# A change to a kernel

A Trainium2 kernel in raw Bass. Each change is traced through the code before it is run; then its result is given, and at the end why.

## The inputs

From the reference program:

~~~python
D_MODEL = 1024
BATCH = 1
SEQ = 1024
DEPTH = 1
N_META = 16
EPS = 1e-6
N_BRANCH = 4
POOL_WINDOWS = (2, 4, 8, 16)
POOL_GROUP = 64
POOL_W = POOL_GROUP * 4
MLA_HEADS = 8
QK_NOPE = 64
QK_ROPE = 32
V_DIM = 64
Q_RANK = 256
KV_RANK = 128
ROPE_THETA = 10000.0
MLA_W = MLA_HEADS * V_DIM
Q_BLOCK = 128
CONF_W = 256
CONF_K = 31
SC_W = 256
SC_K = 3
IN_SPLITS = (POOL_W, POOL_W,
             Q_RANK, KV_RANK, QK_ROPE, MLA_W,
             2 * CONF_W, CONF_W,
             3 * SC_W, SC_W,
             N_BRANCH * D_MODEL)
IN_W = sum(IN_SPLITS)
N_MEM = 256
D_MIX = D_MODEL
ML_HEADS = 4
ML_DH = D_MIX // 2 // ML_HEADS
ML_W = ML_HEADS * ML_DH
ML_CHUNK = 64
CONV_W = 4
FX_HEADS = 8
FX_DH = (D_MIX - ML_W) // FX_HEADS
FX_W = FX_HEADS * FX_DH
X_HEADS = 4
X_DH = D_MODEL // X_HEADS
D_FF = 4 * D_MODEL
IN_SIZES = (2 * ML_W, ML_W, ML_W, ML_HEADS, ML_HEADS, FX_W, FX_W, FX_W, FX_HEADS)
IN_COLS = 4 * ML_W + 2 * ML_HEADS + 3 * FX_W + FX_HEADS
def setup_inputs(seed=0):
    out = dict(first_inputs(seed))
    for name, value in second_inputs(seed + 1).items():
        if name != "x":
            out[name + "_2"] = value
    return out
def setup_inputs(seed=0):
    import zlib
    import numpy as np
    out = dict(_drawn_inputs(seed))
    spreads = {}
    factors = {'gate_bias': 8.0,
     'q_norm_g': 8.0,
     'kv_norm_g': 8.0,
     'conf_dw_b': 4.3,
     'conf_ln_g': 2.965,
     'conf_ln_b': 7.571,
     'ml_conv_b_2': 8.0,
     'ml_b_i_2': 64.0,
     'ml_b_f_2': 42.072,
     'fx_b_f_2': 34.928,
     'ln_x_2': 6.886,
     'ln_mem_2': 4.911}
    for name, (base, spread) in spreads.items():
        noise = np.random.default_rng([zlib.crc32(name.encode()), seed]).standard_normal(out[name].shape)
        drawn = base * np.exp(spread * noise) if base else spread * noise
        out[name] = __import__('jax').numpy.asarray(drawn.astype(out[name].dtype))
    for name, factor in factors.items():
        out[name] = (out[name] * factor).astype(out[name].dtype)
    return out
~~~

## The kernel

This version passes the check below. Parts that the changes do not touch are left out, as marked.

~~~python
from contextlib import ExitStack, contextmanager
import numpy as np
import concourse.bass as bass
from concourse import mybir
F32 = mybir.dt.float32
F32R = mybir.dt.float32r
ALU = mybir.AluOpType
ACT = mybir.ActivationFunctionType
AX = mybir.AxisListType
ds = bass.ds
P = 128
D = 1024
KT = D // P
S = 1024
ST = S // P
META = 16
L = META + S
HB = 512
# ... lines 19 to 44 left out
FIRST = {}
_n = 0
for _name, _it, _w in SEGMENTS:
    FIRST[_name] = _n
# ... lines 49 to 66 left out
        self.order, self.first = order, first
# ... lines 68 to 74 left out
        self.bank = banks
# ... lines 76 to 88 left out
TILES = (4, 5, 6, 7, 0, 1, 2, 3)
HALVES = {"w_o": 0, "ml_v": 2, "fx_v": 3, "w_out": 4, "w_xo": 6, "ffn": 8}
class Chain:
    def __init__(self, eng, sem):
        self.eng, self.sem, self.n, self.base = eng, sem, 0, 0
# ... lines 94 to 99 left out
        n0 = self.n
# ... lines 101 to 104 left out
def block_kernel(nc, x_d, meta_d, units_d, vecs_d, grows_d, consts_d, rope_d, poolw_d, mem_d, out_d):
# ... lines 106 to 109 left out
    x_t = x_d.rearrange("(t p) d -> p t d", p=P)
# ... lines 111 to 113 left out
    with ctx:
        def sb(name, shape, dt=F32):
            return ctx.enter_context(nc.sbuf_tensor(name, shape, dt))
        def sem(name):
            return ctx.enter_context(nc.semaphore(name))
        A_hi = sb("A_hi", [P, KT, L], F32R)
        A_lo = sb("A_lo", [P, KT, L], F32R)
# ... lines 121 to 124 left out
        ident, neg_future, neg_past, ones = (consts[:, j, :] for j in range(4))
        vecs = sb("vecs", [P, VCOLS])
        pool_w = sb("pool_w", [P, 2, P])
        stat = sb("stat", [P, 96])
# ... lines 129 to 144 left out
        def vec(name, j=0, rows=slice(0, P)):
            c = VEC[name] + j
            return vecs[rows, c:c + 1]
        X = xr("X", 0, [P, ST, D])
# ... lines 149 to 152 left out
        pre_t = norm_temps("pre", 0)
# ... lines 154 to 160 left out
        rope = ar("rope", 57472, [P, L])
# ... lines 162 to 165 left out
        mla_tmp = ar("mla_tmp", 79040, [P, S])
        mla_v = xr("mla_v", 0, [P, 9, P])
        mla_k = xr("mla_k", 4608, [P, 2, L])
        mla_p = xr("mla_p", 12928, [P, 2, L])
        mla_q = xr("mla_q", 21248, [P, 2, S])
        cq_raw = ar("cq_raw", 61632, [P, 2, S])
        ckv_raw = ar("ckv_raw", 70848, [P, L])
        cq_sq = ar("cq_sq", 0, [P, 2, S])
        ckv_sq = ar("ckv_sq", 8192, [P, L])
        diag = ar("diag", 12352, [P, ST, P])
        diag_meta = ar("diag_meta", 16448, [P, META])
# ... lines 177 to 203 left out
        ln1_t = norm_temps("ln1", 41216)
        ml_v = ar("ml_v", 0, [P, ST, 4, P + 1])
        rows = {nm: ar(f"row_{nm}", 16512 + 4096 * j, [P, S]) for j, nm in
# ... lines 207 to 234 left out
        ln2_t = norm_temps("ln2", 0)
        U_hi = ar("U_hi", 0, [P, KT, S], F32R)
        U_lo = ar("U_lo", 32768, [P, KT, S], F32R)
        relu = ar("relu", 65536, [P, 2, S])
        relu2 = ar("relu2", 73728, [P, S])
        lnf_t = norm_temps("lnf", 0)
        ps = ctx.enter_context(nc.psum_tensor("ps", [P, 8, HB], F32))
        def pair(k):
            return ps[:, 2 * k:2 * k + 2, :]
        w_landed = [sem("w_landed0"), sem("w_landed1")]
# ... lines 245 to 251 stand in the diff
        NORM = {"pre": (0, 0), "ln1": (9, 16), "lnmem": (17, 32), "lnx": (19, 48), "ln2": (27, 64)}
        STD = {"pre": 0, "ln1": 9, "lnmem": 17, "lnx": 19, "ln2": 20}
        NORM_END = {"pre": 9, "ln1": 17, "lnmem": 19, "lnx": 27, "ln2": 35}
        st_sq, st_col, st_std, st_diag, st_bc, cq_f, cq_h, cq_l = (sem(f"cq_{k}") for k in
            ("sq", "col", "std", "diag", "bc", "f", "h", "l"))
        kr_ready = sem("kr_ready")
        def asems(tag, more):
            return {k: sem(f"{tag}_{k}") for k in ("projA", "aux", "qk", "negmax", "p", "t", "pt", "pv", "o", "oT", "res",
                                                   "out") + more}
        s_mla, s_fx = asems("mla", ("proj", "projV", "hi")), asems("fx", ())
        cz, cln_f, cln_m, cln_sq, cln_col, cln_std, cln_diag, cln_bc, cln_n, cln_s, cln_f2, cln_hi, cln_lo = (
            sem(f"conf_{k}") for k in ("z", "conv", "mean", "sq", "col", "std", "diag", "bc", "norm", "silu", "prod", "hi", "lo"))
        g_sig, g_mul = sem("gate_sig"), sem("gate_mul")
        GATED = {"mla": 0, "conf": KT, "sc": 2 * KT, "pool": 3 * KT}
        sc_f, sc_h, sc_l = sem("sc_f"), sem("sc_h"), sem("sc_l")
        pl_p, pl_mm, pl_f, pl_h, pl_l = (sem(f"pool_{k}") for k in ("p", "mm", "f", "h", "l"))
        sp_hi, sp_lo = sem("split_hi"), sem("split_lo")
        SPLIT = {"m": 0, "mix": KT, "xo": 2 * KT}
        x_moved = sem("x_moved")
        y_sq, y_cp, y_std, post_g_in, x_new = sem("y_sq"), sem("y_cp"), sem("y_std"), sem("post_g_in"), sem("x_new")
        y_new = sem("y_new")
        sw = {k: sem(f"sweep_{k}") for k in ("ml_v", "fx_v", "w_out", "w_xo", "ffn")}
        bank_done = sem("bank_done")
        r_f, r_ln, r_u, r_m, r_tr, r_tc, r_em, rows_out = (sem(f"rows_{k}") for k in
            ("f", "ln", "u", "m", "tr", "tc", "em", "out"))
        ml = {k: sem(f"ml_{k}") for k in ("negm", "z", "conv", "qk", "sc", "mask", "decay", "pT", "num", "h1", "sq", "ss", "std",
                                          "h2", "hT", "out", "osig")}
        mem_in = sem("mem_in")
        xa = {k: sem(f"xa_{k}") for k in ("k", "v", "q", "sc", "nm", "p", "pn", "t", "pt", "vh", "o", "out")}
        ff = {k: sem(f"ff_{k}") for k in ("relu", "sq", "hi", "lo")}
        lf_std, lf_out, lf_st, lf_g = sem("lnf_std"), sem("lnf_out"), [sem("lnf_store0"), sem("lnf_store1")], sem("lnf_g")
        block = ctx.enter_context(nc.Block())
        @block.sync
        def _(sp):
            def load(n, slot, width, landed_from=None, n_static=None):
                sp.dma_start(w_raw[:, slot, 0:width], units_d[ds(n, 1), :, 0:width].rearrange("a p c -> (a p) c")
                             if not isinstance(n, int) else units_d[n, :, 0:width]).then_inc(w_landed[slot], 16)
            for name, iterations, widths in SEGMENTS:
                n0 = FIRST[name]
                if iterations == 1:
                    for u, width in enumerate(widths):
                        if n0 + u >= 2:
                            sp.wait_ge(w_lo_ready, n0 + u - 1)
                        load(n0 + u, (n0 + u) % 2, width)
                else:
                    with sp.Fori(0, iterations) as i:
                        for u, width in enumerate(widths):
                            sp.wait_ge(w_lo_ready, i * len(widths) + (n0 + u - 1))
# ... lines 300 to 306 left out
        def _(pool):
            def low(n, slot):
                pool.wait_ge(w_hi_ready, n + 1)
                nc.gpsimd.tensor_tensor(w_lo[:, slot, :], w_raw[:, slot, :], w_hi[:, slot, :].bitcast(F32),
                                        ALU.subtract).then_inc(w_lo_ready, 1)
# ... lines 312 to 319 left out
                    low(b - 1, 0)
            split = FIRST["ml_if"] + 2
            lows(0, split)
            for o, t in enumerate(TILES):
                pool.wait_ge(y_new, o + 1)
                nc.gpsimd.tensor_tensor(X[:, t, :], X[:, t, :], Y[:, t, :], ALU.add).then_inc(x_new, 1)
# ... lines 326 to 339 stand in the diff
            def unit(n, slot, k, meta_bank=None):
                pe.wait_ge(w_lo_ready, n + 1)
                outs = halves(k)
                if meta_bank is not None:
                    outs = outs + [(ps[:, meta_bank, 0:META], slice(0, META))]
                passes(outs, slot, 0, range(KT), P, A_hi, A_lo).then_inc(unit_done, 1)
            def transposes(src, out_of, count):
                last = None
                for j in range(count):
                    last = nc.tensor.transpose(out_of(j), src(j), ident)
                return last
            def norm(name, xn, tiles, pairs=(0, 1), free=None, between=None):
                s, (c0, _) = s_norm, NORM[name]
                for o in range(tiles):
                    if free is not None and o < 2:
                        free(o)
                    pe.wait_ge(s["xn"], c0 + o + 1)
                    if o >= 2:
                        pe.wait_ge(s["lo"], c0 + o - 1)
                    transposes(lambda j: xn[:, o % 2, j * P:(j + 1) * P],
# ... lines 360 to 367 stand in the diff
                    pe.wait_ge(s_norm["lo"], c0 + 4)
                    for u in range(units):
                        if o == 4:
# ... lines 371 to 383 stand in the diff
                for o, t in enumerate(tiles):
                    if kp == 0 and free is not None:
                        free(o)
                    tok = slice(off + t * P, off + (t + 1) * P)
                    for j in range(2):
                        k = 2 * kp + j
                        for q, (v, w) in enumerate(((hi, w_hi), (hi, w_lo), (lo, w_hi))):
                            last = nc.tensor.matmul(ps[:, bank + t, :], v[:, k, tok], w[:, slot, j * HB:(j + 1) * HB],
                                                    start=(k == 0 and q == 0), stop=(k == KT - 1 and q == 2))
# ... lines 393 to 437 stand in the diff
                    hh, qb, n, _, _ = steps.of(st)
                    head_ready(st)
                    prev = steps.before(st)
                    if prev is not None:
                        pe.wait_ge(s["p"], i * 16 + (prev + 1))
                    c = 0
                    while c < n:
                        w = min(HB, n - c)
                        last = nc.tensor.matmul(ps[:, steps.bank[st % ST] + c // HB, 0:w], q[0:rows, hh, qb * P:(qb + 1) * P],
                                                k[0:rows, hh, c:c + w], start=True, stop=True)
# ... lines 448 to 489 left out
            def turn_output(i, s, bank, o_sb):
                pe.wait_ge(s["o"], i * 2 + 2)
                for b in range(ST):
                    last = nc.tensor.transpose(ps[:, bank + b // 4, (b % 4) * P:(b % 4 + 1) * P], o_sb[:, b, :], ident)
                last.then_inc(s["oT"], 1)
            n0 = FIRST["mla_heads"]
            with pe.Fori(0, 4) as i:
                n = i * 2 + n0
                s = s_mla
                slot = n0 % 2
                pe.wait_ge(w_lo_ready, n + 1)
# ... lines 501 to 506 stand in the diff
                    out = ps[0:META, 7, 0:P] if b == 0 else ps[:, 5 + (b - 1) // 4, ((b - 1) % 4) * P:((b - 1) % 4 + 1) * P]
                    for q, (v, w) in enumerate(((ckv_hi, w_hi), (ckv_hi, w_lo), (ckv_lo, w_hi))):
                        last = nc.tensor.matmul(out, v[:, cols], w[:, slot, 640:768], start=(q == 0), stop=(q == 2))
                last.then_inc(s["proj"], 1)
                pe.wait_ge(s["res"], i + 1)
                passes([(ps[:, 0, :], slice(0, HB)), (ps[:, 1, :], slice(HB, S))],
                       slot, 256, range(2), P, cq_hi, cq_lo).then_inc(s["proj"], 1)
                pe.wait_ge(s["projV"], i * 2 + 1)
                pe.wait_ge(s["projA"], i * 6 + 3)
                passes([(ps[0:64, 3, :], slice(META, META + HB)), (ps[0:64, 4, :], slice(META + HB, L)),
                        (ps[0:64, 2, 0:META], slice(0, META))], slot, 512, [None], 64, ckv_hi, ckv_lo).then_inc(s["proj"], 1)
                passes([(ps[0:64, 5, :], slice(META, META + HB)), (ps[0:64, 6, :], slice(META + HB, L)),
# ... lines 519 to 524 stand in the diff
                          mla_p, mla_pT, 96, head_ready, lambda: pe.wait_ge(s["projA"], i * 6 + 6))
                pe.wait_ge(w_lo_ready, n + 2)
                passes([(ps[:, 5, :], slice(META, META + HB)), (ps[:, 6, :], slice(META + HB, L))],
                       (n0 + 1) % 2, 0, range(KT), P, A_hi, A_lo).then_inc(unit_done, 1)
                turn_output(i, s, 0, mla_o)
            pe.wait_ge(s_mla["res"], 5)
            n0 = FIRST["conf_in"]
            for u in range(6):
                if u in (2, 3):
                    pe.wait_ge(in_evac, 3 + u - 1)
# ... lines 535 to 537 left out
            pe.wait_ge(in_evac, 3 + 4)
            def gates(b, kts, hi, lo):
                n0 = FIRST[f"gates_{b}"]
                with pe.Fori(0, KT // 4) as i:
                    for h in range(2):
# ... lines 543 to 547 left out
                        pe.wait_ge(w_lo_ready, i * 6 + (n0 + u + 1))
# ... lines 549 to 551 left out
                        last.then_inc(unit_done, 1)
                pe.wait_ge(g_sig, GATED[b] + KT + 2)
                pe.wait_ge(g_mul, GATED[b] + KT + 2)
# ... lines 555 to 557 left out
            for u in range(8):
                if u in (2, 3, 6, 7):
                    pe.wait_ge(in_evac, 7 + {2: 1, 3: 2, 6: 2, 7: 2}[u])
# ... lines 561 to 579 left out
                if u == 5:
                    pe.wait_ge(cln_diag, 1)
                    for hb in range(2):
                        last = nc.tensor.matmul(ps[:, 6 + hb, :], ones, c_diag[:, 4 * hb:4 * hb + 4, :], start=True, stop=True)
                    last.then_inc(cln_bc, 1)
            n0 = FIRST["pool_in"]
            for u in range(4):
                pe.wait_ge(in_evac, 9 + (u + 1))
                unit(n0 + u, (n0 + u) % 2, u % 2, 4 + u % 2 if u < 2 else None)
            pe.wait_ge(in_evac, 9 + 6)
            pe.wait_ge(cln_lo, 2)
# ... lines 591 to 596 stand in the diff
                    last = nc.tensor.matmul(ps[:, 4 + 2 * t + hb, :], pool_w[:, t, :], pool_p[:, t, hb * HB:(hb + 1) * HB],
                                            start=True, stop=True)
                last.then_inc(pl_mm, 1)
            pe.wait_ge(pl_l, 2)
            gates("pool", 2, pool_hi, pool_lo)
            def sweep(name, split, hi, lo, off, evac):
                n0 = FIRST[name]
                for kp in range(4):
                    pe.wait_ge(sp_lo, SPLIT[split] + 2 * kp + 2)
                    sweep_unit(n0 + kp, (n0 + kp) % 2, kp, hi, lo, off)
                for kp in range(4):
                    sweep_unit(n0 + 4 + kp, (n0 + kp) % 2, kp, hi, lo, off,
# ... lines 609 to 615 stand in the diff
                if o == 4:
                    pe.wait_ge(r_f, 3)
            for kp in range(4):
                sweep_unit(n0 + kp, (n0 + kp) % 2, kp, A_hi, A_lo, META, free=rows_read)
            n0 = FIRST["ml_o"]
            for u in range(4):
                pe.wait_ge(sw["ml_v"], 2 * u + 2)
                unit(n0 + u, (n0 + u) % 2, (2, 3, 0, 1)[u])
# ... lines 624 to 639 left out
            def ml_head(i, next_k, next_q):
                pe.wait_ge(ml["qk"], i * 2 + 2)
                pe.wait_ge(ml["out"], i + 1)
                step = 0
                for tb in range(2):
                    for sb_ in range(4 * tb + 4):
                        c0 = max(sb_ * P, tb * HB)
                        w = (tb + 1) * HB - c0
                        if step >= 2:
                            pe.wait_ge(ml["pT"], i * 12 + (step - 1))
# ... lines 650 to 652 left out
                    pe.wait_ge(ml["pT"], i * 12 + step)
# ... lines 654 to 678 left out
            norm("lnmem", mem_t_[1], 2, (2, 3), lambda o: pe.wait_ge(sw["fx_v"], 2 * o + 6))
# ... lines 680 to 698 left out
            c0 = NORM["lnx"][0]
            def turned(i, o, e, read):
                pe.wait_ge(sw["w_out"], read)
                pe.wait_ge(s_norm["xn"], i * 2 + (c0 + o + 1))
                pe.wait_ge(s_norm["lo"], i * 2 + (c0 + o - 1))
                transposes(lambda j: lnx_t[1][:, e, j * P:(j + 1) * P],
                           lambda j: ps[:, (6, 0)[e] + j // 4, (j % 4) * P:(j % 4 + 1) * P], KT).then_inc(s_norm["tr"], 1)
            pe.wait_ge(sw["w_out"], ST + 2)
            n0 = FIRST["x_k"]
            with pe.Fori(0, 2) as i:
                for u in range(4):
                    pe.wait_ge(w_lo_ready, i * 4 + (n0 + u + 1))
                    pe.wait_ge(xa["k"], i * 4 + (u + 1))
                    passes([(ps[:, 4 + u % 2, 0:256], slice(0, 256))], (n0 + u) % 2, 0, range(KT), P, mem_hi, mem_lo)\
                        .then_inc(unit_done, 1)
# ... lines 714 to 716 left out
            pe.wait_ge(sw["w_out"], 2 * ST)
# ... lines 718 to 725 left out
            pe.wait_ge(s_norm["lo"], NORM_END["lnx"])
            n0 = FIRST["x_heads"]
            with pe.Fori(0, 4) as i:
# ... lines 729 to 744 left out
                for qb in range(ST):
# ... lines 746 to 750 left out
                    for mt in range(2):
                        last = nc.tensor.transpose(ps[:, 4 + qb % 2, mt * P:(mt + 1) * P], x_p[:, qb % 4, mt * P:(mt + 1) * P], ident)
# ... lines 753 to 755 left out
                for dt in range(2):
                    for hb in range(2):
                        for mt in range(2):
                            last = nc.tensor.matmul(ps[:, (6, 0)[dt] + hb, :], x_vh[:, mt, dt * P:(dt + 1) * P],
                                                    x_pT[:, mt, hb * HB:(hb + 1) * HB], start=(mt == 0), stop=(mt == 1))
                    last.then_inc(xa["o"], 1)
# ... lines 762 to 768 stand in the diff
                for u in range(u0, 8):
                    if u0 == 0 and u < 4:
                        pe.wait_ge(sw["ffn"], i * 16 + (2 * u + 2))
                    if u >= 4:
                        pe.wait_ge(ff["relu"], i * 8 + (u - 3))
                    unit(n + u, (n0 + u) % 2, ffn_pair(u))
                for kp in range(4):
                    pe.wait_ge(ff["lo"], i * 8 + (2 * kp + 3))
                    sweep_unit(n + (8 + kp), (n0 + kp) % 2, kp, U_hi, U_lo, 0,
                               free=lambda o: pe.wait_ge(ff["relu"], i * 8 + 8))
                for kp in range(4):
                    sweep_unit(n + (12 + kp), (n0 + kp) % 2, kp, U_hi, U_lo, 0,
                               free=lambda o: pe.wait_ge(sw["ffn"], i * 16 + (8 + o + 1)))
# ... lines 782 to 785 left out
        def _(act):
            chain = Chain(act, act_chain)
            fn = nc.scalar.activation
            def feed(n, slot, half):
                act.wait_ge(w_landed[slot], (half + 1) * 16)
                fn(w_hi[:, slot, :], w_raw[:, slot, :], ACT.Copy).then_inc(w_hi_ready, 1)
            def settle():
                act.sem_inc(settled, 1)
            def after(n_first, i, per, u):
                n = n_first + u
                if isinstance(i, int):
                    n += i * per
                    if n + 2 < UNITS:
                        act.wait_ge(unit_done, n + 1)
                        feed(n + 2, n % 2, (n + 2) // 2)
                else:
                    act.wait_ge(unit_done, i * per + (n + 1))
                    feed(i * per + (n + 2), n % 2, i * (per // 2) + (n + 2) // 2)
            def bank_ready(half, o, unit):
                if o + 1 < ST:
                    act.wait_ge(bank_done, 7 * half + o + 1)
                else:
                    act.wait_ge(unit_done, unit + 1)
            def done(n_first, i, per, u):
                act.wait_ge(unit_done, i * per + (n_first + u + 1))
            def norm(s, src, xn_t, dst_hi, order, col, off, pairs=(0, 1), ready=None, then=None):
                g, xn, sq = xn_t
                j = GROWS.index(s)
                c0, _ = NORM[s]
                act.dma_start(g[:, :], grows_d[j:j + 1, :].to_broadcast([P, D])).then_inc(s_norm["g"], 16)
                def stats(o):
                    if ready is not None:
                        ready(o)
                    chain(fn(sq[:, :], src(order[o]), ACT.Square, accum_out=stat[:, col + o:col + o + 1]))
                    fn(stat[:, col + 8 + o:col + 9 + o], stat[:, col + o:col + o + 1], ACT.Sqrt, scale=1.0 / D,
                       bias=vec("eps")).then_inc(s_norm["std"], 1)
                ahead = len(order) if then is not None else 1
                for o in range(ahead):
                    stats(o)
                if then is not None:
                    then()
                for o, t in enumerate(order):
                    if o + 1 < len(order) and o + 1 >= ahead:
                        stats(o + 1)
                    act.wait_ge(s_norm["tr"], c0 + o + 1)
                    fn(dst_hi[:, :, off + t * P:off + (t + 1) * P], pair(pairs[o % 2]).rearrange("p a (b c) -> p (a b) c", c=P),
# ... lines 832 to 852 stand in the diff
                if t == 0:
                    fn(A_hi[:, :, 0:META], ps[:, 4, 0:KT * META].rearrange("p (a b) -> p a b", b=META), ACT.Copy)\
                        .then_inc(s_norm["hi"], 1)
                else:
                    fn(A_hi[:, :, META + (t - 1) * P:META + t * P], pair((t - 1) % 2).rearrange("p a (b c) -> p (a b) c", c=P),
                       ACT.Copy).then_inc(s_norm["hi"], 1)
            n0 = FIRST["mla_in"]
# ... lines 860 to 883 stand in the diff
                first, per, cum = steps.first, steps.per, steps.cum
                def probs(st):
                    n = steps.of(st)[2]
                    act.wait_ge(s["negmax"], i * 16 + (st + 1))
                    if st >= 2:
                        act.wait_ge(s["t"], i * per + cum[st - 1])
                    fn(p[:, st % 2, 0:n], steps.scores(ps, st), ACT.Exp, bias=stat[:, 64 + st:65 + st], scale=scale,
# ... lines 891 to 911 left out
            act.wait_ge(cq_l, 2)
            act.sem_inc(s_mla["aux"], 1)
            with act.Fori(0, 4) as i, chain.loop(i, 4, 16 + 2):
# ... lines 915 to 925 left out
                fn(mla_k[0:64, 0, META:L], ps[0:64, 3:5, :], ACT.Copy).then_inc(s["projA"], 1)
                act.wait_ge(unit_done, n + 1)
                chain(fn(mla_k[0:64, 1, 0:META], ps[0:64, 7, 0:META], ACT.Copy))
                fn(mla_k[0:64, 1, META:L], ps[0:64, 5:7, :], ACT.Copy).then_inc(s["projA"], 1)
                after(n0, i, 2, 0)
                attention(i, s, MLA_STEPS, mla_p, mla_pT, 96 ** -0.5)
                act.wait_ge(unit_done, n + 2)
# ... lines 933 to 936 left out
                fn(mla_hi[:, ds(i, 1), :].rearrange("p a c -> p (a c)"), mla_tmp[:, :], ACT.Copy).then_inc(s["hi"], 1)
            n0 = FIRST["conf_in"]
            for u in range(6):
                done(n0, 0, 6, u)
                if u < 2:
                    chain(fn(c_gate[:, u, 0:META], ps[:, 4 + u, 0:META], ACT.Sigmoid))
                    fn(c_gate[:, u, META:L], pair(u), ACT.Sigmoid).then_inc(in_evac, 1)
                if u == 4:
                    act.wait_ge(cz, 2)
                if u >= 4:
                    fn(sil_cg[:, u - 4, :], pair(u % 2), ACT.Silu).then_inc(in_evac, 1)
# ... lines 948 to 1057 left out
            fn(em_col[:, :, :], ps[:, 6:8, :].rearrange("p a (b c) -> p (a b) c", c=P)[:, :, ML_F_ROW:ML_F_ROW + 4], ACT.Exp,
               scale=-1.0).then_inc(r_em, 1)
# ... lines 1060 to 1085 left out
            def ml_head(i, next_k, next_q):
                act.dma_start(negm_bc[:, :], negm_d[ds(i, 1), :].to_broadcast([P, S])).then_inc(ml["negm"], 16)
                act.wait_ge(ml["negm"], i * 16 + 16)
                step = 0
                for tb in range(2):
                    for sb_ in range(4 * tb + 4):
                        c0 = max(sb_ * P, tb * HB)
# ... lines 1093 to 1096 left out
                        bias = u_col[:, sb_, ds(i, 1)]
# ... lines 1098 to 1161 left out
            c0 = NORM["lnx"][0]
# ... lines 1163 to 1236 left out
            act.dma_start(lnf_t[0][:, :], grows_d[6:7, :].to_broadcast([P, D])).then_inc(lf_g, 16)
            for o, t in enumerate(TILES):
                act.wait_ge(sw["ffn"], 8 + 56 + o + 1)
                chain(fn(lnf_t[2][:, :], X[:, t, :], ACT.Square, accum_out=stat[:, t:t + 1]))
                fn(stat[:, 8 + t:9 + t], stat[:, t:t + 1], ACT.Sqrt, scale=1.0 / D, bias=vec("eps")).then_inc(lf_std, 1)
        @block.vector
        def _(dve):
            chain = Chain(dve, dve_chain)
            v = nc.vector
            class Norm:
# ... lines 1247 to 1251 left out
                def xn(self):
# ... lines 1253 to 1258 left out
                    if o >= 2:
                        dve.wait_ge(s_norm["tr"], self.c0 + o - 1)
                    v.scalar_tensor_tensor(self.t[1][:, o % 2, :], self.src(self.order[o]), stat[:, c:c + 1], self.t[0][:, :],
                                           ALU.mult, ALU.mult).then_inc(s_norm["xn"], 1)
                def low(self, o):
                    dve.wait_ge(s_norm["hi"], self.c0 + o + 1)
                    cols = slice(self.off + self.order[o] * P, self.off + (self.order[o] + 1) * P)
                    v.tensor_tensor(self.lo[:, :, cols], pair(self.pairs[o % 2]).rearrange("p a (b c) -> p (a b) c", c=P),
                                    self.hi[:, :, cols].bitcast(F32), ALU.subtract).then_inc(s_norm["lo"], 1)
# ... lines 1268 to 1276 left out
            for t in range(-1, ST):
# ... lines 1278 to 1283 left out
                if nt < ST:
                    dve.wait_ge(s_norm["std"], nt + 2)
                    chain(v.reciprocal(stat[:, 8 + nt:9 + nt], stat[:, 8 + nt:9 + nt]))
                    if nt >= 1:
                        dve.wait_ge(s_norm["tr"], nt)
                    v.scalar_tensor_tensor(xn[:, (nt + 1) % 2, :], X[:, nt, :], stat[:, 8 + nt:9 + nt], g[:, :],
                                           ALU.mult, ALU.mult).then_inc(s_norm["xn"], 1)
                dve.wait_ge(s_norm["hi"], t + 2)
                if t < 0:
                    v.tensor_tensor(A_lo[:, :, 0:META], ps[:, 4, 0:KT * META].rearrange("p (a b) -> p a b", b=META),
                                    A_hi[:, :, 0:META].bitcast(F32), ALU.subtract).then_inc(s_norm["lo"], 1)
                else:
                    cols = slice(META + t * P, META + (t + 1) * P)
# ... lines 1297 to 1333 stand in the diff
                    n = steps.of(st)[2]
                    dve.wait_ge(s["qk"], i * 16 + (st + 1))
                    chain(v.tensor_tensor(scores[:, n - P:n], scores[:, n - P:n], neg_future, ALU.add))
                    chain(v.tensor_reduce(stat[:, 64 + st:65 + st], scores, AX.X, ALU.max))
                    v.tensor_scalar(stat[:, 64 + st:65 + st], stat[:, 64 + st:65 + st], -scale, None, ALU.mult)\
                        .then_inc(s["negmax"], 1)
# ... lines 1340 to 1354 left out
            dve.sem_inc(s_mla["res"], 1)
            dve.sem_inc(s_mla["out"], 1)
            with dve.Fori(0, 4) as i, chain.loop(i, 4, 4 + 32 + 2):
                s = s_mla
                for hh, (cnt, b0) in enumerate(((1, 3), (3, 0))):
# ... lines 1360 to 1362 left out
                    rotary(mla_q[r64, hh, :], lambda r: ps[r, b0:b0 + 2, :], mla_rot, slice(META, L)).then_inc(s["projV"], 1)
# ... lines 1364 to 1367 left out
                v.tensor_tensor(mla_tmp[:, :], pair(0).rearrange("p a b -> p (a b)"), sil_mg[:, :], ALU.mult).then_inc(s["res"], 1)
                dve.wait_ge(s["hi"], i + 1)
# ... lines 1370 to 1374 left out
            for t in range(2):
                dve.wait_ge(unit_done, n0 + 3 + t)
# ... lines 1377 to 1390 left out
            def gates(b, first, kind):
                n0 = FIRST[f"gates_{b}"]
                if first:
                    dve.sem_inc(g_mul, 2)
# ... lines 1395 to 1503 left out
            ln1 = Norm("ln1", lambda t: X[:, t, :], ln1_t, A_hi, A_lo, TILES, 32, META, (2, 3))
# ... lines 1505 to 1563 left out
            def ml_head(i, next_k):
# ... lines 1565 to 1569 left out
                step = 0
                for tb in range(2):
                    for sb_ in range(4 * tb + 4):
                        c0 = max(sb_ * P, tb * HB)
# ... lines 1574 to 1628 left out
            def residual(key, i, hb, last_unit, then=None):
                half = HALVES[key] + hb
# ... lines 1631 to 1645 left out
            c0 = NORM["lnx"][0]
            def lnx_tile(i, o, e):
# ... lines 1648 to 1652 left out
                cols = ds(i * (2 * P) + (META + o * P), P)
# ... lines 1654 to 1676 left out
            ln2 = Norm("ln2", lambda t: X[:, t, :], ln2_t, A_hi, A_lo, TILES, 0, META)
# ... lines 1678 to 1683 left out
            dve.sem_inc(ff["lo"], 1)
# ... lines 1685 to 1690 left out
                    v.tensor_tensor(U_lo[:, u, :], relu2[:, :], U_hi[:, u, :].bitcast(F32), ALU.subtract).then_inc(ff["lo"], 1)
# ... lines 1692 to 1710 left out
def _units(i):
# ... lines 1712 to 1727 left out
        for place, cols in groups:
# ... lines 1729 to 1732 left out
    def halves(w):
        for hb in range(2):
            for kp in range(4):
                put(slabs(w, kp, hb * HB))
    off = {}
# ... lines 1738 to 1740 left out
        off[nm] = c
# ... lines 1742 to 1809 left out
def _vectors(i):
# ... lines 1811 to 1813 left out
    def cols(w):
# ... lines 1815 to 1852 left out
def kernel(**inputs):
# ... lines 1854 to 1856 left out
    pool_w = np.zeros((P, 2, P), np.float32)
# ... lines 1858 to 1878 left out
~~~

## The check

Each version is built for the chip and then run in the instruction-level simulator with its race detector on. The run must end, and the outputs must be finite and agree with the reference within bounds. A version can fail by a data race, a semaphore race, a deadlock, NaN or inf, wrong values, a read of memory that it has not written, or a refusal by the build. The simulator fills memory that was never written with NaN and refuses most reads of bytes that still belong to an earlier tile.

## Change 1, to the kernel above

~~~diff
--- before.py
+++ after.py
@@ -245,7 +245,7 @@
         w_hi_ready, w_lo_ready, unit_done = sem("w_hi_ready"), sem("w_lo_ready"), sem("unit_done")
         settled = sem("settled")
         act_chain, dve_chain = sem("act_chain"), sem("dve_chain")
-        consts_in, x_in, meta_in = sem("consts_in"), sem("x_in"), sem("meta_in")
+        consts_in, meta_in, late_in, x_in = sem("consts_in"), sem("meta_in"), sem("late_in"), [sem(f"x_in{c}") for c in range(4)]
         in_evac = sem("in_evac")
         in_evac_v = sem("in_evac_v")
         s_norm = {k: sem(f"norm_{k}") for k in ("g", "std", "xn", "tr", "hi", "lo")}
@@ -326,14 +326,15 @@
             lows(split, UNITS)
         @block.tensor
         def _(pe):
-            def passes(outs, slot, off, kts, m, hi, lo, step=P):
+            def passes(outs, slot, off, kts, m, hi, lo, step=P, first=True, final=True):
                 last = None
                 for j, k in enumerate(kts):
                     o = off + j * step
                     for q, (w, v) in enumerate(((w_hi, hi), (w_hi, lo), (w_lo, hi))):
                         for out, cols in outs:
                             last = nc.tensor.matmul(out, w[:, slot, o:o + m], v[:, k, cols] if k is not None else v[:, cols],
-                                                    start=(j == 0 and q == 0), stop=(j == len(kts) - 1 and q == 2))
+                                                    start=(first and j == 0 and q == 0),
+                                                    stop=(final and j == len(kts) - 1 and q == 2))
                 return last
             def halves(k, rows=slice(0, P), off=META):
                 return [(ps[rows, 2 * k, :], slice(off, off + HB)), (ps[rows, 2 * k + 1, :], slice(off + HB, off + S))]
@@ -360,8 +361,8 @@
                                lambda j: ps[:, 2 * pairs[o % 2] + j // 4, (j % 4) * P:(j % 4 + 1) * P], KT).then_inc(s["tr"], 1)
                     if between is not None:
                         between(o)
-            def lead_in(name, n0, units, pairs=(0, 1)):
-                c0 = NORM[name][0]
+            def lead_in(c0, n0, units, pairs=(0, 1), half=1):
+                cols = slice(META + half * HB, META + (half + 1) * HB)
                 def work(o):
                     if o < 4:
                         return
@@ -371,13 +372,13 @@
                             pe.wait_ge(w_lo_ready, n0 + u + 1)
                         for k in range(2 * (o - 4), 2 * (o - 4) + 2):
                             for q, (w, v) in enumerate(((w_hi, A_hi), (w_hi, A_lo), (w_lo, A_hi))):
-                                nc.tensor.matmul(ps[:, 2 * pairs[u] + 1, :], w[:, (n0 + u) % 2, k * P:(k + 1) * P], v[:, k, META + HB:L],
+                                nc.tensor.matmul(ps[:, 2 * pairs[u] + half, :], w[:, (n0 + u) % 2, k * P:(k + 1) * P], v[:, k, cols],
                                                  start=(k == 0 and q == 0), stop=(k == KT - 1 and q == 2))
                 return work
-            def lead_out(name, n0, units, pairs=(0, 1)):
+            def lead_out(name, n0, units, pairs=(0, 1), half=0):
                 pe.wait_ge(s_norm["lo"], NORM_END[name])
                 for u in range(units):
-                    passes(halves(pairs[u])[0:1], (n0 + u) % 2, 0, range(KT), P, A_hi, A_lo).then_inc(unit_done, 1)
+                    passes(halves(pairs[u])[half:half + 1], (n0 + u) % 2, 0, range(KT), P, A_hi, A_lo).then_inc(unit_done, 1)
             def sweep_unit(n, slot, kp, hi, lo, off, tiles=TILES, free=None, signal=True, bank=0):
                 pe.wait_ge(w_lo_ready, n + 1)
                 last = None
@@ -393,45 +394,51 @@
                     if kp == 3 and signal and o + 1 < len(tiles):
                         last.then_inc(bank_done, 1)
                 last.then_inc(unit_done, 1)
-            pe.wait_ge(consts_in, 48)
+            pe.wait_ge(consts_in, 32)
             pe.wait_ge(s_norm["xn"], 1)
             for j in range(KT):
                 last = nc.tensor.transpose(ps[:, 4, j * META:(j + 1) * META], pre_t[1][0:META, 0, j * P:(j + 1) * P],
                                            ident[0:META, 0:META])
             last.then_inc(s_norm["tr"], 1)
+            n0 = FIRST["mla_in"]
+            lead = lead_in(1, n0, 2, (2, 3), half=0)
             for t in range(ST):
                 pe.wait_ge(s_norm["xn"], t + 2)
                 if t >= 2:
                     pe.wait_ge(s_norm["lo"], t)
                 transposes(lambda j: pre_t[1][:, (t + 1) % 2, j * P:(j + 1) * P],
                            lambda j: ps[:, 2 * (t % 2) + j // 4, (j % 4) * P:(j % 4 + 1) * P], KT).then_inc(s_norm["tr"], 1)
-            pe.wait_ge(s_norm["lo"], ST + 1)
-            n0 = FIRST["mla_in"]
-            for u in range(4):
-                if u >= 2:
-                    pe.wait_ge(in_evac, u - 1)
-                unit(n0 + u, (n0 + u) % 2, u % 2, None if u < 2 else 4 + u % 2)
+                lead(t)
+            lead_out("pre", n0, 2, (2, 3), half=1)
+            pe.wait_ge(in_evac, 1)
+            unit(n0 + 2, n0 % 2, 0, 4)
             pe.wait_ge(st_sq, 1)
             for b in range(ST):
                 for t in range(2):
-                    nc.tensor.matmul(ps[:, 6, b:b + 1], cq_sq[:, t, b * P:(b + 1) * P], ones[:, 0:1],
-                                     start=(t == 0), stop=(t == 1))
+                    last = nc.tensor.matmul(ps[:, 5, 32 + b:33 + b], cq_sq[:, t, b * P:(b + 1) * P], ones[:, 0:1],
+                                            start=(t == 0), stop=(t == 1))
+            last.then_inc(st_col, 1)
+            pe.wait_ge(w_lo_ready, n0 + 4)
+            outs = halves(3)
+            slot = (n0 + 3) % 2
+            passes(outs, slot, 0, range(0, 4), P, A_hi, A_lo, final=False)
+            pe.wait_ge(st_diag, 1)
+            for hb in range(2):
+                last = nc.tensor.matmul(ps[:, 2 + hb, :], ones, diag[:, 4 * hb:4 * hb + 4, :], start=True, stop=True)
+            last.then_inc(st_bc, 1)
+            passes(outs, slot, 4 * P, range(4, KT), P, A_hi, A_lo, first=False)
+            passes([(ps[:, 5, 0:META], slice(0, META))], slot, 0, range(KT), P, A_hi, A_lo).then_inc(unit_done, 1)
             pe.wait_ge(st_sq, 2)
             for b in range(ST):
-                nc.tensor.matmul(ps[:, 6, 8 + b:9 + b], ckv_sq[:, META + b * P:META + (b + 1) * P], ones[:, 0:1],
+                nc.tensor.matmul(ps[:, 5, 40 + b:41 + b], ckv_sq[:, META + b * P:META + (b + 1) * P], ones[:, 0:1],
                                  start=True, stop=True)
-            nc.tensor.matmul(ps[0:META, 6, 16:17], ckv_sq[:, 0:META], ones[:, 0:1], start=True, stop=True).then_inc(st_col, 1)
+            nc.tensor.matmul(ps[0:META, 5, 48:49], ckv_sq[:, 0:META], ones[:, 0:1], start=True, stop=True).then_inc(st_col, 1)
             pe.wait_ge(in_evac, 3)
-            pe.wait_ge(kr_ready, 1)
-            pe.wait_ge(st_diag, 1)
-            for hb in range(2):
-                last = nc.tensor.matmul(ps[:, hb, :], ones, diag[:, 4 * hb:4 * hb + 4, :], start=True, stop=True)
-            last.then_inc(st_bc, 1)
             pe.wait_ge(st_diag, 2)
             for hb in range(2):
-                nc.tensor.matmul(ps[:, 2 + hb, :], ones, diag[:, 4 * hb:4 * hb + 4, :], start=True, stop=True)
-            nc.tensor.matmul(ps[:, 7, 0:META], ones[0:META, :], diag_meta[0:META, :], start=True, stop=True).then_inc(st_bc, 1)
-            pe.wait_ge(cq_l, 2)
+                nc.tensor.matmul(ps[:, hb, :], ones, diag[:, 4 * hb:4 * hb + 4, :], start=True, stop=True)
+            nc.tensor.matmul(ps[:, 5, 64:64 + META], ones[0:META, :], diag_meta[0:META, :], start=True, stop=True).then_inc(st_bc, 1)
+            pe.wait_ge(cq_l, 1)
             def attention(i, s, steps, q, k, v_of, p, pT, rows, head_ready, turn_ready):
                 first, per, cum = steps.first, steps.per, steps.cum
                 def scores(st):
@@ -501,6 +508,8 @@
                 passes([(o, slice(c.start - META, c.stop - META)) for o, c in
                         ((ps[:, 3, :], slice(META, META + HB)), (ps[:, 4, :], slice(META + HB, L)))],
                        slot, 0, range(2), P, cq_hi, cq_lo).then_inc(s["proj"], 1)
+                pe.wait_ge(cq_l, 2)
+                pe.wait_ge(kr_ready, 1)
                 pe.wait_ge(s["aux"], i + 1)
                 for b in range(9):
                     cols = slice(0, META) if b == 0 else slice(META + (b - 1) * P, META + b * P)
@@ -519,6 +528,7 @@
                         (ps[0:64, 7, 0:META], slice(0, META))], slot, 576, [None], 64, ckv_hi, ckv_lo).then_inc(unit_done, 1)
                 def head_ready(st):
                     if st == 0:
+                        pe.wait_ge(kr_ready, 2)
                         pe.wait_ge(s["projV"], i * 2 + 2)
                         pe.wait_ge(s["projA"], i * 6 + 5)
                 attention(i, s, MLA_STEPS, mla_q, mla_k, lambda b, hh, r: mla_v[0:r, b, hh * 64:(hh + 1) * 64],
@@ -591,6 +601,7 @@
             gates("conf", 2, conf_hi, conf_lo)
             pe.wait_ge(sc_l, 2)
             gates("sc", 2, sc_hi, sc_lo)
+            pe.wait_ge(late_in, 32)
             for t in range(2):
                 pe.wait_ge(pl_p, t + 1)
                 for hb in range(2):
@@ -609,7 +620,7 @@
                                free=lambda o: pe.wait_ge(evac, o + 1))
             sweep("w_o", "m", A_hi, A_lo, META, y_cp)
             n0 = FIRST["ml_if"]
-            norm("ln1", ln1_t[1], ST, (2, 3), lambda o: pe.wait_ge(y_cp, ST + 2 * o + 2), lead_in("ln1", n0, 1))
+            norm("ln1", ln1_t[1], ST, (2, 3), lambda o: pe.wait_ge(y_cp, ST + 2 * o + 2), lead_in(NORM["ln1"][0], n0, 1))
             lead_out("ln1", n0, 1)
             n0 = FIRST["ml_v"]
             def rows_read(o):
@@ -762,7 +773,7 @@
             pe.wait_ge(xa["out"], 10)
             sweep("w_xo", "xo", A_hi, A_lo, META, sw["w_xo"])
             n0 = FIRST["ffn"]
-            norm("ln2", ln2_t[1], ST, (0, 1), lambda o: pe.wait_ge(sw["w_xo"], ST + 2 * o + 6), lead_in("ln2", n0, 2, (2, 3)))
+            norm("ln2", ln2_t[1], ST, (0, 1), lambda o: pe.wait_ge(sw["w_xo"], ST + 2 * o + 6), lead_in(NORM["ln2"][0], n0, 2, (2, 3)))
             lead_out("ln2", n0, 2, (2, 3))
             def ffn_group(i, u0):
                 n = i * 16 + n0
@@ -832,21 +843,22 @@
                        ACT.Copy).then_inc(s_norm["hi"], 1)
             act.dma_start(meta_x[0:META, :], meta_d).then_inc(meta_in, 16)
             act.dma_start(vecs[:, :], vecs_d).then_inc(consts_in, 16)
+            act.dma_start(pre_t[0][:, :], grows_d[0:1, :].to_broadcast([P, D])).then_inc(s_norm["g"], 16)
             act.dma_start(consts[:, :, :], consts_d).then_inc(consts_in, 16)
-            act.dma_start(pool_w[:, :, :], poolw_d).then_inc(consts_in, 16)
-            act.dma_start(pre_t[0][:, :], grows_d[0:1, :].to_broadcast([P, D])).then_inc(s_norm["g"], 16)
-            act.dma_start(X[:, :, :], x_t).then_inc(x_in, 16)
-            act.dma_start(rope[:, :], rope_d).then_inc(meta_in, 16)
+            for c in range(4):
+                act.dma_start(X[:, 2 * c:2 * c + 2, :], x_t[:, 2 * c:2 * c + 2, :]).then_inc(x_in[c], 16)
+            act.dma_start(pool_w[:, :, :], poolw_d).then_inc(late_in, 16)
+            act.dma_start(rope[:, :], rope_d).then_inc(late_in, 16)
             feed(0, 0, 0)
             feed(1, 1, 0)
-            act.wait_ge(meta_in, 32)
-            act.wait_ge(consts_in, 48)
+            act.wait_ge(meta_in, 16)
+            act.wait_ge(consts_in, 32)
             chain(fn(pre_t[2][0:META, :], meta_x[0:META, :], ACT.Square, accum_out=stat[0:META, 16:17]))
             fn(stat[0:META, 17:18], stat[0:META, 16:17], ACT.Sqrt, scale=1.0 / D, bias=vec("eps", rows=slice(0, META)))\
                 .then_inc(s_norm["std"], 1)
-            act.wait_ge(x_in, 16)
             for t in range(ST + 1):
                 if t < ST:
+                    act.wait_ge(x_in[t // 2], 16)
                     chain(fn(pre_t[2][:, :], X[:, t, :], ACT.Square, accum_out=stat[:, t:t + 1]))
                     fn(stat[:, 8 + t:9 + t], stat[:, t:t + 1], ACT.Sqrt, scale=1.0 / D, bias=vec("eps")).then_inc(s_norm["std"], 1)
                 act.wait_ge(s_norm["tr"], t + 1)
@@ -860,24 +872,24 @@
             act.wait_ge(s_norm["lo"], ST + 1)
             for u in range(2):
                 done(n0, 0, 4, u)
-                fn(cq_raw[:, u, :], pair(u), ACT.Identity).then_inc(in_evac, 1)
+                fn(cq_raw[:, u, :], pair(2 + u), ACT.Identity).then_inc(in_evac, 1)
                 after(n0, 0, 4, u)
             act.wait_ge(in_evac, 2)
             fn(cq_sq[:, :, :], cq_raw[:, :, :], ACT.Square).then_inc(st_sq, 1)
-            done(n0, 0, 4, 2)
+            act.wait_ge(st_col, 1)
+            fn(stat[:, 32:40], ps[:, 5, 32:40], ACT.Sqrt, scale=1.0 / 256, bias=vec("eps")).then_inc(st_std, 1)
             chain(fn(ckv_raw[:, 0:META], ps[:, 4, 0:META], ACT.Identity))
             fn(ckv_raw[:, META:L], pair(0), ACT.Identity).then_inc(in_evac, 1)
             after(n0, 0, 4, 2)
             act.wait_ge(in_evac, 3)
             fn(ckv_sq[:, :], ckv_raw[:, :], ACT.Square).then_inc(st_sq, 1)
-            after(n0, 0, 4, 3)
-            act.wait_ge(st_col, 1)
-            fn(stat[:, 32:40], ps[:, 6, 0:8], ACT.Sqrt, scale=1.0 / 256, bias=vec("eps")).then_inc(st_std, 1)
-            fn(stat[:, 40:48], ps[:, 6, 8:16], ACT.Sqrt, scale=1.0 / 128, bias=vec("eps")).then_inc(st_std, 1)
-            fn(stat[0:META, 48:49], ps[0:META, 6, 16:17], ACT.Sqrt, scale=1.0 / 128, bias=vec("eps", rows=slice(0, META)))\
-                .then_inc(st_std, 1)
             act.wait_ge(cq_f, 1)
             fn(cq_hi[:, :, :], cq_raw[:, :, :], ACT.Copy).then_inc(cq_h, 1)
+            act.wait_ge(st_col, 2)
+            fn(stat[:, 40:48], ps[:, 5, 40:48], ACT.Sqrt, scale=1.0 / 128, bias=vec("eps")).then_inc(st_std, 1)
+            fn(stat[0:META, 48:49], ps[0:META, 5, 48:49], ACT.Sqrt, scale=1.0 / 128, bias=vec("eps", rows=slice(0, META)))\
+                .then_inc(st_std, 1)
+            after(n0, 0, 4, 3)
             act.wait_ge(cq_f, 2)
             fn(ckv_hi[:, :], ckv_raw[:, :], ACT.Copy).then_inc(cq_h, 1)
             def attention(i, s, steps, p, pT, scale):
@@ -1297,37 +1309,41 @@
                     v.tensor_tensor(A_lo[:, :, cols], pair(t % 2).rearrange("p a (b c) -> p (a b) c", c=P),
                                     A_hi[:, :, cols].bitcast(F32), ALU.subtract).then_inc(s_norm["lo"], 1)
             n0 = FIRST["mla_in"]
-            dve.wait_ge(unit_done, n0 + 4)
             r64, r96 = slice(64, 96), slice(96, 128)
             def rotary(dst_of, src_of, tmp, rope_cols):
                 chain(v.tensor_tensor(tmp[r64, 0:rope_cols.stop - rope_cols.start], src_of(r96), rope[r96, rope_cols], ALU.mult))
                 chain(v.tensor_tensor(dst_of, src_of(r64), rope[r64, rope_cols], ALU.mult))
                 return v.tensor_tensor(dst_of, dst_of, tmp[r64, 0:rope_cols.stop - rope_cols.start], ALU.add)
-            chain(rotary(mla_k[r64, 0, 0:META], lambda r: ps[r, 5, 0:META], mla_tmp, slice(0, META)))
-            chain(rotary(mla_k[r64, 0, META:L], lambda r: ps[r, 2:4, :], mla_tmp, slice(META, L)))
-            v.tensor_copy(mla_k[r64, 1, :], mla_k[r64, 0, :]).then_inc(kr_ready, 1)
-            dve.wait_ge(st_std, 3)
-            chain(v.reciprocal(stat[:, 32:48], stat[:, 32:48]))
-            chain(v.reciprocal(stat[0:META, 48:49], stat[0:META, 48:49]))
             id_b = ident.rearrange("p (a c) -> p a c", a=1).to_broadcast([P, ST, P])
             def diagonal(dst, c):
                 return v.tensor_tensor(dst, id_b, stat[:, c:c + 8].rearrange("p (a b) -> p a b", b=1).to_broadcast([P, ST, P]),
                                        ALU.mult)
+            dve.wait_ge(st_std, 1)
+            chain(v.reciprocal(stat[:, 32:40], stat[:, 32:40]))
             diagonal(diag[:, :, :], 32).then_inc(st_diag, 1)
             dve.wait_ge(st_bc, 1)
-            chain(v.tensor_scalar(diag_meta[0:META, :], ident[0:META, 0:META], stat[0:META, 48:49], None, ALU.mult))
-            diagonal(diag[:, :, :], 40).then_inc(st_diag, 1)
-            bc = pair(0).rearrange("p a b -> p (a b)")
+            bc = pair(1).rearrange("p a b -> p (a b)")
             chain(v.scalar_tensor_tensor(cq_raw[:, 0, :], cq_raw[:, 0, :], vec("q_g", 0), bc, ALU.mult, ALU.mult))
             v.scalar_tensor_tensor(cq_raw[:, 1, :], cq_raw[:, 1, :], vec("q_g", 1), bc, ALU.mult, ALU.mult).then_inc(cq_f, 1)
             dve.wait_ge(cq_h, 1)
             v.tensor_tensor(cq_lo[:, :, :], cq_raw[:, :, :], cq_hi[:, :, :].bitcast(F32), ALU.subtract).then_inc(cq_l, 1)
+            dve.wait_ge(st_std, 3)
+            chain(v.reciprocal(stat[:, 40:48], stat[:, 40:48]))
+            chain(v.reciprocal(stat[0:META, 48:49], stat[0:META, 48:49]))
+            chain(v.tensor_scalar(diag_meta[0:META, :], ident[0:META, 0:META], stat[0:META, 48:49], None, ALU.mult))
+            diagonal(diag[:, :, :], 40).then_inc(st_diag, 1)
+            dve.wait_ge(unit_done, n0 + 4)
+            dve.wait_ge(late_in, 32)
             dve.wait_ge(st_bc, 2)
-            chain(v.scalar_tensor_tensor(ckv_raw[:, 0:META], ckv_raw[:, 0:META], vec("kv_g"), ps[:, 7, 0:META], ALU.mult, ALU.mult))
-            v.scalar_tensor_tensor(ckv_raw[:, META:L], ckv_raw[:, META:L], vec("kv_g"), pair(1).rearrange("p a b -> p (a b)"),
+            chain(rotary(mla_k[r64, 0, 0:META], lambda r: ps[r, 5, 0:META], mla_tmp, slice(0, META)))
+            chain(v.scalar_tensor_tensor(ckv_raw[:, 0:META], ckv_raw[:, 0:META], vec("kv_g"), ps[:, 5, 64:64 + META], ALU.mult, ALU.mult))
+            v.scalar_tensor_tensor(ckv_raw[:, META:L], ckv_raw[:, META:L], vec("kv_g"), pair(0).rearrange("p a b -> p (a b)"),
                                    ALU.mult, ALU.mult).then_inc(cq_f, 1)
             dve.wait_ge(cq_h, 2)
             v.tensor_tensor(ckv_lo[:, :], ckv_raw[:, :], ckv_hi[:, :].bitcast(F32), ALU.subtract).then_inc(cq_l, 1)
+            chain(rotary(mla_k[r64, 0, META:L], lambda r: ps[r, 6:8, :], mla_tmp, slice(META, L)))
+            dve.sem_inc(kr_ready, 1)
+            v.tensor_copy(mla_k[r64, 1, :], mla_k[r64, 0, :]).then_inc(kr_ready, 1)
             def attention(i, s, steps, scale, o_sb):
                 def maximum(st):
                     scores = steps.scores(ps, st)
~~~

### Trace

1. Hunks, in order.
- Semaphores: `x_in` becomes four, `late_in` is new.
- `passes`: new `first`, `final`.
- `lead_in`/`lead_out`: `lead_in` takes `c0` and `half`, `lead_out` takes `half`.
- PE prologue: units 0 and 1 lead into banks 4 to 7, unit 2 goes to banks 0, 1, 4, unit 3 to banks 6, 7, 5. Sums go to bank 5 columns 32 to 48, broadcasts to banks 2, 3 then 0, 1 and bank 5 columns 64 to 79.
- PE heads: waits on `cq_l` and `kr_ready` move in, and `head_ready` gains one.
- PE pool: `late_in` wait. The ln1 and ln2 calls now pass `c0`.
- ACT: DMA order, waits 16 and 32, split `x_in`, reordered evacuation and roots.
- DVE: query scaling first, rotary last, `kr_ready` in two steps.

2. Do the load counts agree? `consts_in` receives vecs and consts, so 32; PE and ACT wait for 32. `meta_in` receives one DMA, and ACT waits for 16. `late_in` receives pool_w and rope, 32; both waits ask for 32, the full sum, so neither transfer can be partial. DMA completion is not FIFO per issuing engine, as the Trainium skill says in its DMA page; each X chunk has its own semaphore and `act.wait_ge(x_in[t // 2], 16)` takes t=0,1 to chunk 0 and t=7 to chunk 3. DVE reads X only after `std`, which follows that wait. DVE lines 1268 to 1276 are left out, so any wait there on the old counts is unseen.

3. Can the lead overwrite bank 4 while the meta tile is there? `lead(t)` returns for t<4. At t=4 it waits `lo` >= c0+4 = 5, which is the meta tile plus tiles 0 to 3. Bank 4 was read for A_hi and A_lo at `lo` 1. Columns are META to META+512, exactly tiles 0 to 3, since this norm runs in natural order. Trips t=4..7 take k = 0,1 through 6,7, with start at k=0 and stop at k=7. Banks are 2*2+0 = 4 and 2*3+0 = 6, while the transposes use 0 to 3. No overlap.

4. `lead_out` waits `lo` >= NORM_END["pre"] = 9, which is 1+8. It writes banks 5 and 7 from columns META+512 on, and raises `unit_done` to 1 and 2. ACT then copies `pair(2 + u)`: banks 4,5, then 6,7. During the first copy PE writes only bank 7. `feed` of units 2 and 3 waits for `unit_done` 1 and 2, so weight slots are free.

5. Unit 2 waits `in_evac` 1, so bank 4 has been read; banks 0, 1 were last read by DVE before `lo` 9. `w_lo_ready` 3 comes from the feed already issued. Unit 2 makes `unit_done` 3.

6. Query sums into bank 5: `st_sq` 1 follows ACT's wait `in_evac` 2, so bank 5 is free. Each column has start at t=0 and accumulates at t=1 with nothing between. A later start in the bank clears bits, not data, per the PSUM page of the Trainium skill, so finished columns keep their values. ACT waits `st_col` 1 where it once waited for unit 2's `unit_done`. Is that enough for banks 0, 1, 4? The sum matmuls follow unit 2 on PE, and that skill's TensorE page says matmuls complete in program order, so yes.

7. Does PE touch bank 5 while ACT reads columns 32 to 39? After `st_col` PE runs the first half of unit 3 in banks 6, 7 (evacuated at `in_evac` 2, implied by `st_sq` 1), then waits `st_diag` 1. That needs DVE after `st_std` 1, ACT's read completed. Only later does the meta group write bank 5. Ordered.

8. The split accumulation: `range(0, 4)`, offset 0, `final=False`; then offset 4*P, `range(4, KT)`, `first=False`. For j=0, o=4*P and k=4; for j=3, o=7*P. Start occurs once per bank, stop once. The starts between go to banks 2, 3, so the bits in 6, 7 survive. The meta pass then raises `unit_done` to 4, once.

9. Key side: `st_sq` 2 follows `in_evac` 3. Columns 40 to 47 and 48 are written, `st_col` 2, ACT reads, `st_std` 3, DVE sets `st_diag` 2, then PE writes banks 0, 1 (after `in_evac` 3) and bank 5 columns 64 to 79. DVE reads bank 5 only after `st_bc` 2; PE has no bank 5 write left until the heads. The second write of `diag` follows `st_bc` 1, so its first reader is finished.

10. Do the arena regions collide under the new order? `cq_sq` is bytes 0 to 8191, `ckv_sq` 8192 to 12351, `diag` 12352 to 16447, `diag_meta` 16448 on; cq_raw ends at 69824, ckv_raw starts at 70848. The norm temporaries start at 0 and are dead by `lo` 9 and ACT's in-order chain. The declarations of cq_hi and cq_lo are left out, although cq_hi may now be written while `ckv_sq` is live; nothing printed puts them on those bytes.

11. Same-engine dependencies on DVE: the reciprocal of 32 to 39 is chained before `diagonal`. Those of 40 to 47 and 48 are chained, then `diag_meta` is chained. cq_raw's second multiply signals `cq_f`, ACT makes cq_hi, and `cq_h` 1 gates cq_lo. ACT's cq_raw write and square are covered by `st_sq`, `st_col`, `st_std`. The body of `Chain` is partly unseen.

12. Heads at i=0: PE waits `cq_l` 1, then writes banks 3 and 4. Bank 3 held the query broadcast, read by DVE before `cq_f` 1, itself before `cq_l` 1. Bank 4 was evacuated at `in_evac` 3. cq_hi is covered through `cq_h` 1. Before banks 5, 6, 7 come `cq_l` 2 and `kr_ready` 1. The rotary's reads of bank 5 and `ps[r, 6:8, :]` are chained ahead of `dve.sem_inc(kr_ready, 1)`, so the increment follows their completion. Banks 0, 1, read for ckv, are covered by `cq_l` 2.

13. Could scores read mla_k rows 64 to 95 of half 1 too early? `head_ready` at st 0 waits `kr_ready` 2, the copy's own increment. The first increment is issued before the copy on the same engine, so a value of 1 cannot come from the copy. ACT writes partitions 0 to 63 meanwhile. mla_k overlies X; X's last reads precede `std` and `xn`.

14. Is there a cycle? ACT at `cq_f` 1 needs DVE at `st_bc` 1, PE at `st_diag` 1, DVE at `st_std` 1, and ACT issued that earlier. PE's `w_lo_ready` 4 needs the feed after `unit_done` 2, also earlier. ACT's wait for `unit_done` 4 follows `st_col` 2, which PE issues after it. DVE's `unit_done` 4 and `late_in` waits rest on nothing from DVE. No ring closes.

15. The later parts: pool's matmul waits `late_in` 32 before reading pool_w. `lead_in` for ln1 and ln2 receives NORM's first entry, and defaults half=1 there and half=0 in `lead_out` reproduce the old columns and banks.

16. Weighing: no fault found. The riskiest new access is PE's reuse of banks 5 to 7 in head 0 while the rotary may still read them; `pe.wait_ge(kr_ready, 1)` behind the chained rotary closes it. Residual doubt rests on unseen load waits and on the unseen place of cq_hi. The forecast is a pass.

Verdict before the run: it passes the check (chance of passing: 84 in 100).

### Result

The version passed the check.

## Why change 1 passed

A near version failed with a data race:

~~~text
PsumBankConflict: PSUM bank conflict (core 0): Activation READ(ps) and the earlier PE WRITE(ps) both use PSUM bank 5, partitions 0-31, and nothing orders them: the earlier instruction is PE instruction #274 and engine Activation is only synchronized with PE instructions through #256.
Prior Instruction I-1301 :  PE Matmult out=[dt.float32@ps_set+2560:[[4096, 128], [1, 16]]] in=[dt.float32r@A_hi_set+1040:[[8320, 128], [1, 16]], dt.float32r@w_lo_set+1152:[[2048, 128], [1, 128]]] start_tensor_calc=False stop_tensor_calc=False tile_size=(128, 128) tile_position=(0, 0) 
[cut]
~~~

From that version to this one:

~~~diff
--- before.py
+++ after.py
@@ -420,5 +420,5 @@
             last.then_inc(st_col, 1)
             pe.wait_ge(w_lo_ready, n0 + 4)
-            outs = halves(3) + [(ps[:, 5, 0:META], slice(0, META))]
+            outs = halves(3)
             slot = (n0 + 3) % 2
             passes(outs, slot, 0, range(0, 4), P, A_hi, A_lo, final=False)
@@ -427,5 +427,6 @@
                 last = nc.tensor.matmul(ps[:, 2 + hb, :], ones, diag[:, 4 * hb:4 * hb + 4, :], start=True, stop=True)
             last.then_inc(st_bc, 1)
-            passes(outs, slot, 4 * P, range(4, KT), P, A_hi, A_lo, first=False).then_inc(unit_done, 1)
+            passes(outs, slot, 4 * P, range(4, KT), P, A_hi, A_lo, first=False)
+            passes([(ps[:, 5, 0:META], slice(0, META))], slot, 0, range(KT), P, A_hi, A_lo).then_inc(unit_done, 1)
             pe.wait_ge(st_sq, 2)
             for b in range(ST):
@@ -1334,6 +1335,6 @@
             dve.wait_ge(unit_done, n0 + 4)
             dve.wait_ge(late_in, 32)
+            dve.wait_ge(st_bc, 2)
             chain(rotary(mla_k[r64, 0, 0:META], lambda r: ps[r, 5, 0:META], mla_tmp, slice(0, META)))
-            dve.wait_ge(st_bc, 2)
             chain(v.scalar_tensor_tensor(ckv_raw[:, 0:META], ckv_raw[:, 0:META], vec("kv_g"), ps[:, 5, 64:64 + META], ALU.mult, ALU.mult))
             v.scalar_tensor_tensor(ckv_raw[:, META:L], ckv_raw[:, META:L], vec("kv_g"), pair(0).rearrange("p a b -> p (a b)"),
~~~

The place most easily broken is bank 5. ACT reads the query sums there with `ps[:, 5, 32:40]` once `st_col` reaches 1, and PE still has unit 3's meta columns to put in the same bank. The PSUM page states the rule: two engines must not be in one bank and quadrant at once, even at disjoint columns.

The near version had `outs = halves(3) + [(ps[:, 5, 0:META], slice(0, META))]`, so the first half of unit 3 wrote bank 5 right after `st_col`, ahead of `pe.wait_ge(st_diag, 1)`. Its message fits. The PE output starts at 2560, which is 5 × 512. The operands at 1040 and 1152 are k = 1 in slot 1, hence that first half. ACT was synchronized only through #256, the write was #274. The ACT instruction is cut off; the Sqrt of `ps[:, 5, 32:40]` is likely.

Here `outs = halves(3)` leaves only banks 6 and 7 before the wait. The meta group comes after `st_diag` 1, which DVE raises only after `st_std` 1, the increment on ACT's Sqrt. That read has therefore finished before bank 5 is written.

The trace in hindsight. Step 7 decided it: it names PE writing banks 6 and 7, then the `st_diag` wait, then the meta group. Step 14 is false in "DVE's `unit_done` 4 and `late_in` waits rest on nothing from DVE": unit 3's `unit_done` comes after `pe.wait_ge(st_diag, 1)`, which DVE raises. No ring follows, because DVE issues that diagonal earlier than its `unit_done` wait. Step 16 ranks the rotary's banks riskiest, while the near fault was step 7's bank 5. Steps 2, 10 and 11 leaned on left-out lines (old load waits, the place of cq_hi, the body of `Chain`); the pass settles those doubts for the simulator. A chip was not run.

To carry over. When small results of one engine share a PSUM bank with a later matmul group, check that every matmul into that bank, even at other columns, waits for the reader's completion signal, not merely the last matmul of the group.
